# A change to a kernel

A Trainium2 kernel in raw Bass. Each change is traced through the code before it is run; then its result is given, and at the end why.

## The inputs

From the reference program:

~~~python
D_MODEL = 1024
BATCH = 1
SEQ = 256
DEPTH = 2
GRID_W = 64
CTX_LEN = 256
N_EVEN = (DEPTH + 1) // 2
N_ODD = DEPTH // 2
MIX_WIDTH = D_MODEL
DA_HEADS = 4
DA_DK = 64
DA_DV = 2 * DA_DK
MLA_HEADS = 4
MLA_NOPE = 128
MLA_ROPE = 64
MLA_V = 128
MLA_Q_LORA = 256
MLA_KV_LORA = 128
EV_IN = 3 * DA_HEADS * 2 * DA_DK + MLA_Q_LORA + MLA_KV_LORA + MLA_ROPE
NA_HEADS = 16
NA_DH = 64
NA_KH = 8
NA_KW = 16
D_FF = -(-8 * D_MODEL // (3 * 256)) * 256
ROPE_THETA = 10000.0
Q_BLOCK = 128
EPS = 1e-6
NEG_INF = -1e30
CHUNK = 64
PE_DIM = 256
M_HEADS = 4
M_DK = 256
M_DV = 256
M_QK = M_HEADS * M_DK
M_V = M_HEADS * M_DV
CONV_K = 4
R_HEADS = 4
R_DK = 256
R_DV = 512
R_QK = R_HEADS * R_DK
R_V = R_HEADS * R_DV
ROPE_BASE = 10000.0
D_FF_2 = 4 * D_MODEL
IN_SIZES = (M_QK, M_QK, M_V, M_V, M_HEADS, M_HEADS, R_QK, R_QK, R_V, R_V, D_MODEL, D_MODEL)
N_IN = M_QK * 2 + M_V * 2 + M_HEADS * 2 + R_QK * 2 + R_V * 2 + D_MODEL * 2
F_GATE_OFFSET = M_QK * 2 + M_V * 2 + M_HEADS
def setup_inputs(seed=0):
    out = dict(first_inputs(seed))
    for name, value in second_inputs(seed + 1).items():
        if name != "x":
            out[name + "_2"] = value
    return out
def setup_inputs(seed=0):
    import zlib
    import numpy as np
    out = dict(_drawn_inputs(seed))
    spreads = {}
    factors = {'da_q_g': 5.784,
     'da_k_g': 5.042,
     'da_lq1': 200.0,
     'da_lk1': 3.212,
     'da_lq2': 3.305,
     'mla_q_a_g': 8.0,
     'mla_kv_a_g': 5.48,
     'mla_q_g': 8.0,
     'mla_k_g': 8.0,
     'mla_kr_g': 8.0,
     'na_q_g': 8.0,
     'na_k_g': 8.0,
     'na_rpb': 5.832,
     'conv_b_2': 8.0,
     'm_norm_g_2': 3.234,
     'r_norm_g_2': 3.182,
     'b_ff2_2': 3.392,
     'norm3_g_2': 21.02,
     'b_ff1_2': 3.148}
    for name, (base, spread) in spreads.items():
        noise = np.random.default_rng([zlib.crc32(name.encode()), seed]).standard_normal(out[name].shape)
        drawn = base * np.exp(spread * noise) if base else spread * noise
        out[name] = __import__('jax').numpy.asarray(drawn.astype(out[name].dtype))
    for name, factor in factors.items():
        out[name] = (out[name] * factor).astype(out[name].dtype)
    return out
~~~

## The kernel

This version passes the check below. Parts that the changes do not touch are left out, as marked.

~~~python
from contextlib import ExitStack
import numpy as np
import concourse.bass as bass
from concourse import mybir
ALU = mybir.AluOpType
ACT = mybir.ActivationFunctionType
F32 = mybir.dt.float32
F32R = mybir.dt.float32r
AX_X = mybir.AxisListType.X
P = 128
D = 1024
KD = D // P
# ... lines 13 to 15 left out
DA_H, DA_DK, DA_DV = 4, 64, 128
ML_H, ML_NOPE, ML_ROPE, ML_V = 4, 128, 64, 128
ML_QL, ML_KVL = 256, 128
ML_QK = ML_NOPE + ML_ROPE
EV_IN = 3 * DA_H * 2 * DA_DK + ML_QL + ML_KVL + ML_ROPE
# ... lines 21 to 26 left out
R_H = 4
QK_SCALE = 1.0 / 16.0
NEG = -1e30
NC_ = 512
# ... lines 31 to 37 stand in the diff
REL_W = 2 * GRID_W - 1
COLS = [("cond", 2 * KD), ("mix_g", 2 * KD), ("ffn_g", 2 * KD), ("n1", 2 * KD), ("n2", 2 * KD), ("n3", 2 * KD),
# ... lines 40 to 46 stand in the diff
    for name, n in items:
        out[name] = (at, at + n)
        at += n
    return out, at
def tables():
    s, n = spans(TABS)
    t = np.zeros((P, n), np.float32)
# ... lines 54 to 59 stand in the diff
    ang = np.stack([(tok // GRID_W).astype(np.float32)[:, None] * inv,
                    (tok % GRID_W).astype(np.float32)[:, None] * inv], 1).astype(np.float32)
    by_tile = ang.reshape(TX, P, 2, half // 2).transpose(1, 0, 2, 3)
    put("cos", np.cos(by_tile))
    put("sin", np.sin(by_tile))
# ... lines 65 to 82 left out
        self.sem, self.name, self.plan, self.count = sem, name, plan, 0
    def now(self, *step, by=1):
        self.count += by
        self.plan[(self.name, step)] = self.count
        return self.sem, by
    def after(self, *step):
        return self.sem, self.plan.get((self.name, step), 1)
    def alias(self, *step):
        self.plan[(self.name, step)] = self.count
# ... lines 92 to 122 left out
def build_program(nc, plan, ins, out):
    x_d, ctx_d, chunks_d, cols_d, rows_d, tabs_d, modb_d, rel_d, brows_d, bgate_d, wgate_d, nrows_d, pT_d = ins
    ctx = ExitStack()
    with ctx:
        def sb(name, shape):
            return ctx.enter_context(nc.sbuf_tensor(name, shape, F32))
        def ev(name):
            return Event(ctx.enter_context(nc.semaphore(name)), name, plan)
# ... lines 131 to 150 left out
        X = place("X", 4 * D)[0][:, :].rearrange("p (t d) -> p t d", t=4)
# ... lines 152 to 154 left out
        SCR = place("SCR", 2048)[0]
        colt = place("colt", ncols)[0]
        rowt = place("rowt", nrows)[0]
        gt = rowt[0:4, 0:1280].rearrange("p (a t) -> p a t", a=5)
        tabt = place("tabt", ntabs)[0]
        wgate = place("wgate", 128)[0]
        wgh = place("wgate_hi", 128, F32R)[0]
        wgl = place("wgate_lo", 128, F32R)[0]
        pT = place("pT", 512)[0]
        bias_ = place("bias_ring", 2 * NC_)[0]
# ... lines 165 to 167 left out
        stat = place("stat", 216)[0]
        small = place("small", 64)[0]
# ... lines 170 to 173 left out
        ring = raw_[:, :].rearrange("p (s n) -> p s n", s=RING)
        w_hi = whi_[:, :].rearrange("p (s n) -> p s n", s=HI_RING)
        w_lo = wlo_[:, :].rearrange("p (s n) -> p s n", s=RING)
        PS = ctx.enter_context(nc.psum_tensor("PS", [P, 8, 512], F32))
        def col(name):
            return colt[:, cs[name][0]:cs[name][1]]
        def row(name):
            return rowt[:, rs[name][0]:rs[name][1]]
        def tab(name, parts=P):
            return tabt[0:parts, ts[name][0]:ts[name][1]]
        ident = tab("ident")
        def pair_of(t, n, k):
            return tuple(a[:, 0:k * n].rearrange("p (k t) -> p k t", k=k) for a in t)
        hT = {4: pair_of((xhi_, xlo_), 512, KD), 2: pair_of((xhi_, xlo_), 256, KD)}
# ... lines 188 to 190 left out
        z0 = big(0, 4 * EV_IN).rearrange("p (t c) -> p t c", t=4)
# ... lines 192 to 207 left out
        nk_ = big(2048, 4096).rearrange("p (t c) -> p t c", t=4)
        v["nv"] = big(6144, 4096).rearrange("p (t c) -> p t c", t=4)
        v["nqT"] = big(10240, 2048).rearrange("p (h t) -> p h t", h=8)
        v["nkT"] = free_a[:, :].rearrange("p (h t) -> p h t", h=8)
# ... lines 212 to 217 stand in the diff
        rg = big(0, 4096).rearrange("p (t c) -> p t c", t=2)
        conv_ins = [big(4096 + 1040 * i, 1036).rearrange("p (s t) -> p s t", s=4) for i in range(2)]
        rqkT = big(4096, 4096).rearrange("p (c t) -> p c t", c=16)
        rv = big(8192, 4096).rearrange("p (t c) -> p t c", t=2)
# ... lines 222 to 226 left out
        ymT = pair_of((bigr(4096, 2048), bigr(6144, 2048)), 256, 8)
        yrT = pair_of((bigr(0, 4096), bigr(8192, 4096)), 256, 16)
        merged = SCR[:, :].rearrange("p (t c) -> p t c", t=2)
        ffT = {l: pair_of((bigr(0, k * n), bigr(k * n, k * n)), n, k) for l, n, k in ((0, 512, 8), (1, 256, 22))}
# ... lines 231 to 236 stand in the diff
        bias_in = [ev(f"bias_in{i}") for i in range(2)]
        hi_ready, lo_ready = ev("hi_ready"), ev("lo_ready")
        shifted, pT_ready, wgate_ready = ev("shifted"), ev("pT_ready"), ev("wgate_ready")
        out_done = ev("out_done")
        vec_chain, act_chain = ev("vec_chain"), ev("act_chain")
        projected = ev("projected")
        stored = ev("stored")
        acted = ev("acted")
        turned = ev("turned")
        copied_v, copied_s = ev("copied_v"), ev("copied_s")
        x_ready, sums_ready, root_ready, normed = ev("x_ready"), ev("sums_ready"), ev("root_ready"), ev("normed")
        cond_ready, mod_rows, mod_turned = ev("cond_ready"), ev("mod_rows"), ev("mod_turned")
        mod_stored, mod_ready = ev("mod_stored"), ev("mod_ready")
        gate_diag, gates_bc = ev("gate_diag"), ev("gates_bc")
        lam_logit, lam_exp = ev("lam_logit"), ev("lam_exp")
        const_ready = ev("const_ready")
# ... lines 253 to 275 left out
                add(("mix", l), 8, tiles, parts(hT[4]), kind=("mod", 0))
# ... lines 277 to 303 left out
        def _(pe):
            reader = {}
            state = {"c": 0, "b": 0}
            split = []
            def claim(*banks):
                for b in banks:
                    if b in reader:
                        pe.wait_ge(*reader.pop(b))
            def take_raw(st, l):
                c = state["c"]
                state["c"] += 1
                plan.setdefault(("first chunk", st, l), c)
                pe.wait_ge(*w_in[c % RING].after(c))
                return c, ring[:, c % RING, :].rearrange("p (k n) -> p k n", k=KC)
            def take_chunk(st, l, k_tiles=KC):
# ... lines 319 to 328 stand in the diff
                mm.then_inc(*projected.now(st, l, j, g))
                plan[("last chunk", st, l, j)] = c
            def product(o, lhs, rhs, start, stop, group=False):
                more = dict(skip_group_check=True) if group else {}
                pe.matmul(o, lhs[0], rhs[0], start=start, stop=False, **more)
                pe.matmul(o, lhs[0], rhs[1], start=False, stop=False, **more)
# ... lines 335 to 341 stand in the diff
                        state["b"] += 1
                    for kg in range(-(-k_tiles // KC)):
                        if need and j == n0:
                            pe.wait_ge(*need(kg))
                        c, w = take_chunk(st, l)
                        for g in range(groups):
                            pair = (j * groups + g) % 2
                            if kg == 0:
                                claim(2 * pair, 2 * pair + 1)
                            for t in range(2):
                                for kt in range(KC * kg, min(KC * kg + KC, k_tiles)):
                                    mm = product(PS[:, 2 * pair + t, :], lhs(kt, 2 * g + t),
                                                 [a[:, kt - KC * kg, :] for a in w], kt == 0, kt == k_tiles - 1)
                            if kg == (k_tiles - 1) // KC:
                                ends(mm, c, st, l, j, g)
                                reader[2 * pair] = reader[2 * pair + 1] = freed.after(st, l, j, g)
# ... lines 358 to 363 stand in the diff
                        if need and j == n0:
                            pe.wait_ge(*need(kg))
                        c, w = take_chunk(st, l)
                        for g in range(groups):
                            pair = (j * groups + g) % 2
                            if kg == 0:
                                claim(2 * pair, 2 * pair + 1)
                            for s in range(4):
                                for kt in range(KC * kg, KC * kg + KC):
                                    mm = product(PS[:, 2 * pair + s // 2, (s % 2) * 256:(s % 2) * 256 + 256],
# ... lines 374 to 382 left out
            def turn(key, nb, tiles, src, width=P, ready=None):
                kind = copies[key][4]
                for b in range(nb):
                    claim(4 + b % 4)
                    for t in range(tiles):
                        if ready and b == 0:
                            pe.wait_ge(*ready(t))
                        mm = pe.transpose(PS[0:width, 4 + b % 4, t * P:(t + 1) * P], src(b, t), ident)
# ... lines 391 to 403 left out
            def norm(key, tiles):
                turn(key, KD, tiles, lambda b, t: xn[:, t, b * P:(b + 1) * P], ready=lambda t: normed.after(key, t))
                return copied(key)
            def attend(ph):
                us = units[ph]
                probT = probsT[ph].rearrange("p (b k) -> p b k", b=2)
                def scores(u):
# ... lines 411 to 414 left out
                    for i, mats in enumerate(d["scores"]):
                        for m, (a, b) in enumerate(mats):
                            mm = pe.matmul(PS[:, s + i, 0:d["nk"]], a, b, start=m == 0, stop=m == len(mats) - 1)
# ... lines 418 to 420 left out
                def turn_probs(u):
# ... lines 422 to 424 left out
                    for j in range(us[u]["nk"] // P):
                        keys = slice(j * P, (j + 1) * P)
                        if ph == "na":
                            mm = pe.matmul(PS[:, b, keys], probs[ph][:, slot, 0, keys], diag[:, u % 2, :],
                                           start=True, stop=True)
                        else:
                            prob = mix4[:, u % 2, :] if ph == "da" else probs[ph][:, slot, 0, :]
                            mm = pe.transpose(PS[:, b, keys], prob[:, keys], ident)
                    mm.then_inc(*probs_turned.now(ph, u))
                    reader[b] = probsT_ready.after(ph, u)
                def values(u):
# ... lines 436 to 440 left out
                    for j in range(n):
                        pT_, val = probT[:, u % 2, j * P:(j + 1) * P], d["value"][j]
                        lhs, rhs = (val, pT_) if ph == "na" else (pT_, val)
                        mm = pe.matmul(PS[:, b, 0:P], lhs, rhs, start=j == 0, stop=j == n - 1)
                    mm.then_inc(*attended.now(ph, u))
# ... lines 446 to 448 left out
                for u in range(len(us)):
                    if u + 2 < len(us):
                        scores(u + 2)
                    if u >= 1:
# ... lines 453 to 487 stand in the diff
                    pe.wait_ge(*gate_diag.after(l, n))
                    claim(b)
                    pe.matmul(PS[:, b, :], tab("ones"), G[:, n * 512:(n + 1) * 512],
                              start=True, stop=True).then_inc(*gates_bc.now(l, n))
                    reader[b] = acted.after("gates", l, n)
            def even_attention():
# ... lines 494 to 507 left out
                for st, first, k_tiles, width in (("uq", 0, 2, 384), ("ukv", 2, 1, 512)):
                    c, w = take_chunk(st, 0, 1)
                    for t in range(4):
                        pair = t % 2
                        claim(2 * pair, 2 * pair + 1)
                        for half in range(2):
                            for kt in range(k_tiles):
                                at = kt * 2 * width + half * width
                                mm = product(PS[:, 2 * pair + half, 0:width], tokens(cT)(first + kt, t),
# ... lines 517 to 529 left out
            def swiglu(l, tiles):
                g = tiles // 2
                need = norm(("ffn", l), tiles)
                n0 = 0
                for part, n in enumerate(FF_PARTS[l]):
                    project_feat("ffn_in", l, n, hT[tiles], g, n0=n0, need=need)
                    project_tok("ffn_out", l, 2, 2 * n, tokens(ffT[l]), g, n0=2 * part,
# ... lines 537 to 545 stand in the diff
            swiglu(0, 4)
            need = norm(("mix", 1), 4)
            project_tok("od_q", 1, 2, KD, tokens(hT[4]), 1, need=need)
            project_tok("od_kv", 1, 4, KD, tokens(hT[4]), 2)
# ... lines 550 to 558 left out
            def scores_pair(l, kind, h, qkT):
                b = 4 if kind == "m" else 4 + h % 2
                claim(b)
                for s in range(2):
                    cols = slice(0, 256) if s == 0 else slice(256, 384)
                    for j in range(2):
                        mm = pe.matmul(PS[:, b, cols], qkT[:, 8 + 2 * h + j, s * P:(s + 1) * P],
# ... lines 566 to 573 left out
            def values_pair(l, kind, h, val, dv):
# ... lines 575 to 577 left out
                for t in range(2):
                    blocks = [pb[:, 0:128]] if t == 0 else [pb[:, 128:256], pb[:, 256:384]]
                    for s, lhs in enumerate(blocks):
                        mm = pe.matmul(PS[:, 6 + t, 0:dv], lhs, val[:, s, h * dv:(h + 1) * dv],
# ... lines 582 to 588 left out
            for l in range(2):
# ... lines 590 to 637 left out
                for part in range(2):
                    project_feat("ff1", l, 4, hT[2], freed=ff_acted, n0=4 * part, need=need)
                    need = None
                    for nb in range(2):
# ... lines 642 to 644 left out
                        for kg in range(4):
# ... lines 646 to 650 left out
                            for t in range(2):
                                for kt in range(KC * kg, KC * kg + KC):
                                    mm = product(PS[:, 4 + 2 * nb + t, :], tokens(ff2T)(kt, t),
# ... lines 654 to 661 left out
                need = norm(("n3", l), 2)
# ... lines 663 to 665 left out
                for j in range(2):
                    claim(2 * j, 2 * j + 1)
                    for t in range(2):
                        for kt in range(2):
                            at = kt * 256 + t * P
                            mm = product(PS[:, 2 * j + t, :], [a[:, at:at + P] for a in pT2],
# ... lines 672 to 674 left out
                used(c)
            plan["split chunks"] = split
        @block.sync
        def _(sp):
            def first(st, l):
# ... lines 680 to 693 stand in the diff
                    sp.wait_ge(*projected.after("used", c - RING))
                if c == first("w_out", 1) + AHEAD:
                    for part in range(2):
                        if part == 0:
                            sp.wait_ge(*projected.after("od_kv", 1, 3, 1))
                        else:
                            sp.wait_ge(*turned.after("nak", 7))
                            sp.wait_ge(*copied_v.after("nak", 6))
                            sp.wait_ge(*copied_s.after("nak", 7))
                        heads = slice(part * 8, part * 8 + 8)
                        for t in range(TX):
                            for half in range(2):
                                row0 = NA_KH - 1 - (2 * t + half)
                                src = rel_d[:, heads, row0:row0 + NA_ROWS, :].rearrange("q h i c -> q h (i c)")
                                sp.dma_start(v["rel"][part][64 * half:64 * half + 64, t], src
                                             ).then_inc(*rel_in[part].now(by=16))
# ... lines 710 to 717 left out
                if ("bias", c - 2) in plan:
                    b = plan[("bias", c - 2)]
                    if b >= 2:
                        sp.wait_ge(*stored.after("bias", b - 2))
                    sp.dma_start(bias_ring[:, b % 2, :], brows_d[b:b + 1, :].partition_broadcast(P)
                                 ).then_inc(*bias_in[b % 2].now(b, by=16))
            sp.wait_ge(*x_ready.after("out"))
            sp.dma_start(out, xn[:, 0:2, :]).then_inc(*out_done.now(by=16))
            sp.wait_ge(out_done.sem, out_done.count)
        @block.gpsimd
        def _(pool):
            def diagonals(l):
                pool.wait_ge(*(mod_ready.after(0) if l == 0 else x_ready.after("ffn_out", 0)))
                for n, (kind, who, half) in enumerate(gate_list(l)):
                    k = kind * 8 + 4 * half
                    columns = modc[l][:, k:k + 4, who:who + 1].to_broadcast([P, 4, P])
# ... lines 734 to 763 stand in the diff
                    src = PS[0:width, 4 + b % 4, 0:tiles * P]
                    if kind == "plain":
                        if b % 2:
                            act.wait_ge(*turned.after(key, b))
                            act.activation(dst(b), src, ACT.Copy).then_inc(*copied_s.now(key, b))
                    elif kind == "parts":
                        act.wait_ge(*turned.after(key, b))
                        act.activation(dst(b)[0], src, ACT.Copy).then_inc(*copied_s.now(key, b))
                    elif kind[0] == "gain":
                        act.wait_ge(*turned.after(key, b))
                        act.activation(dst(b)[0], src, ACT.Copy, scale=gain_of(key, b)).then_inc(*copied_s.now(key, b))
                    else:
                        act.wait_ge(*shifted.after(key, b))
                        act.activation(dst(b)[0], SCR[:, 512 * (b % 4):512 * (b % 4) + tiles * P],
                                       ACT.Copy).then_inc(*copied_s.now(key, b))
            def norm(key, tiles, st=None, l=None, j0=0):
                for half in range(2):
                    if st:
                        split_for(st, l, j0 + half)
                    for t in range(tiles):
                        if st:
                            act.wait_ge(*x_ready.after(st, l, j0 + half, t // 2, t % 2))
                        cols = slice(512 * half, 512 * half + 512)
                        at = 12 * half + t
                        junk = xn[:, t, cols] if key == ("mix", 0) else SCR[:, 0:512]
                        link(act.activation(junk, X[:, t, cols], ACT.Square, accum_out=stat[:, at:at + 1]))
                        if half == 1:
                            link(act.activation(stat[:, 4 + t:5 + t], stat[:, 12 + t:13 + t], ACT.Sqrt,
                                                bias=stat[:, 16 + t:17 + t], scale=1.0 / D), root_ready, key, t)
                    if half == 0:
                        link(act.activation(stat[:, 16:16 + tiles], stat[:, 0:tiles], ACT.Identity, bias=eps,
                                            scale=1.0 / D))
                        act.activation(stat[:, 20:21], stat[:, 16:17], ACT.Sqrt)
                if key not in ("out", ("mix", 0)):
                    copy_turned(key)
# ... lines 799 to 802 left out
            def attend(ph):
# ... lines 804 to 815 left out
                def copy_probs(u):
                    act.wait_ge(*probs_turned.after(ph, u))
                    act.activation(probT[:, u % 2, 0:us[u]["nk"]], PS[:, attention_banks(ph, u)[1], 0:us[u]["nk"]],
                                   ACT.Copy).then_inc(*probsT_ready.now(ph, u))
# ... lines 820 to 825 left out
            def gates(l):
                for n in range(len(gate_list(l))):
                    act.wait_ge(*gates_bc.after(l, n))
                    act.activation(G[:, n * 512:(n + 1) * 512], PS[:, 5 + n % 3, :],
                                   ACT.Copy).then_inc(*acted.now("gates", l, n))
            def modulation(l, j0, n):
                for j in range(j0, j0 + n):
# ... lines 833 to 839 stand in the diff
                for j in range(11):
                    for g in range(tiles // 2):
                        pair = (j * (tiles // 2) + g) % 2
                        split_for("ffn_in", l, j)
                        act.wait_ge(*projected.after("ffn_in", l, j, g))
                        if j * (tiles // 2) + g >= 2:
                            jj, gg = divmod(j * (tiles // 2) + g - 2, tiles // 2)
                            act.wait_ge(*stored.after("hidden", l, jj, gg))
# ... lines 848 to 863 stand in the diff
            modulation(1, 0, 3)
            copy_turned("daq")
            copy_turned("dak")
            attend("da")
            root("cq", 4, 256)
# ... lines 869 to 875 left out
            modulation(1, 7, 2)
            root("mlak", 16, 128)
            modulation(1, 9, 1)
            copy_turned("qn")
# ... lines 880 to 886 stand in the diff
            swiglu(0, 4)
            norm(("mix", 1), 4, "ffn_out", 0, 4)
            split_for("od_q", 1, 1)
            root("naq", 32, 64)
            split_for("od_kv", 1, 1)
# ... lines 892 to 898 left out
            def in_place(st, l, n, buf, func, n0=0):
                for j in range(n0, n0 + n):
                    split_for(st, l, j)
                    act.wait_ge(*stored.after(st, l, j, 0))
# ... lines 903 to 988 left out
        def _(dve):
            def link(ins, e=vec_chain, *key):
                ins.then_inc(*e.now(*key))
                dve.wait_ge(e.sem, e.count)
            def copy_turned(key):
                nb, tiles, width, dst, kind = copies[key]
                def shift(b):
                    dve.wait_ge(*turned.after(key, b))
                    k, m = kind[1], modc[key[1]]
                    for i in range(tiles // 2):
                        at = 512 * (b % 4) + 256 * i
                        ins = dve.tensor_scalar(SCR[:, at:at + 256], PS[:, 4 + b % 4, 256 * i:256 * i + 256],
                                                m[:, (k + 1) * 8 + b, i:i + 1], m[:, k * 8 + b, i:i + 1],
                                                ALU.mult, ALU.add)
                    ins.then_inc(*shifted.now(key, b))
                for b in range(nb):
                    src = PS[0:width, 4 + b % 4, 0:tiles * P]
                    if kind == "plain":
                        if b % 2 == 0:
                            dve.wait_ge(*turned.after(key, b))
                            dve.tensor_copy(dst(b), src).then_inc(*copied_v.now(key, b))
                        continue
                    if kind[0] == "mod":
                        if b == 0:
                            shift(0)
                        if b + 1 < nb:
                            shift(b + 1)
                    dve.wait_ge(*copied_s.after(key, b))
                    hi, lo = dst(b)
                    if kind == "parts":
                        ins = dve.tensor_tensor(lo, src, hi.bitcast(F32), ALU.subtract)
                    elif kind[0] == "gain":
                        ins = dve.scalar_tensor_tensor(lo, src, gain_of(key, b), hi.bitcast(F32), ALU.mult, ALU.subtract)
                    else:
                        ins = dve.tensor_tensor(lo, SCR[:, 512 * (b % 4):512 * (b % 4) + tiles * P], hi.bitcast(F32),
                                                ALU.subtract)
                    ins.then_inc(*copied_v.now(key, b))
            def split(pair, src):
                link(dve.tensor_copy(pair[0], src))
                return dve.tensor_tensor(pair[1], src, pair[0].bitcast(F32), ALU.subtract)
            def norm(key, tiles):
                for t in range(tiles):
                    dve.wait_ge(*root_ready.after(key, t))
                    link(dve.reciprocal(stat[:, 8 + t:9 + t], stat[:, 4 + t:5 + t]))
                    dve.tensor_scalar(xn[:, t, :], X[:, t, :], stat[:, 8 + t:9 + t], None,
                                      ALU.mult).then_inc(*normed.now(key, t))
                if key not in ("out", ("mix", 0)):
                    copy_turned(key)
# ... lines 1037 to 1069 left out
            def attend(ph):
# ... lines 1071 to 1099 left out
                def outs(u):
                    d, b = us[u], attention_banks(ph, u)[2]
                    if ph == "na":
                        part, k, q = d["out"]
# ... lines 1104 to 1122 left out
            def modulation(l, part):
                if l == 0:
                    dve.wait_ge(*modb_in.after())
                j0 = sum(MOD_PARTS[l][:part])
                n = MOD_PARTS[l][part]
                dve.wait_ge(*mod_turned.after(l, j0 + n - 1))
                m = modc[l][:, 4 * j0:4 * (j0 + n), :]
# ... lines 1130 to 1138 stand in the diff
                         *((mod_ready, l) if kind == 4 else (vec_chain,)))
            def gated_add(st, l, j, g, pair, gate_of, xs):
                tmp = SCR[:, 1024:2048].rearrange("p (t n) -> p t n", t=2)
                dve.tensor_tensor(tmp[:, 0], PS[:, 2 * pair, :], gate_of[0], ALU.mult).then_inc(*vec_chain.now())
                dve.tensor_tensor(tmp[:, 1], PS[:, 2 * pair + 1, :], gate_of[1],
                                  ALU.mult).then_inc(*stored.now(st, l, j, g))
                dve.wait_ge(vec_chain.sem, vec_chain.count)
                dve.tensor_tensor(xs[:, 0], xs[:, 0], tmp[:, 0], ALU.add).then_inc(*x_ready.now(st, l, j, g, 0))
                dve.wait_ge(stored.sem, stored.count)
# ... lines 1148 to 1156 left out
            def store(st, l, n, groups, dst, n0=0):
                for j in range(n0, n0 + n):
                    for g in range(groups):
                        pair = (j * groups + g) % 2
                        o = dst(j, g)
                        dve.wait_ge(*projected.after(st, l, j, g))
                        dve.tensor_copy(o, pair_view(pair)[:, :, 0:o.shape[2]]).then_inc(*stored.now(st, l, j, g))
            def swiglu(l, tiles):
                g_n = tiles // 2
                norm(("ffn", l), tiles)
                n0 = 0
                for part, n in enumerate(FF_PARTS[l]):
                    for j in range(n0, n0 + n):
                        for g in range(g_n):
# ... lines 1171 to 1175 left out
                            split([a[:, k:k + 2, g * 256:(g + 1) * 256] for a in ffT[l]],
                                  s.rearrange("p (s t) -> p s t", s=2)).then_inc(*stored.now("hidden", l, j, g))
                    n0 += n
                    residual("ffn_out", l, 2, g_n, [gate(l, 5, g) for g in range(g_n)], 2 * part)
            def add_mask(part):
                dve.wait_ge(*rel_in[part].after())
# ... lines 1182 to 1203 stand in the diff
                rope(halves(qk[:, t]), t, squares)
            link(dve.memset(small[:, 16:17], 0.0), pre_turn, "da")
            modulation(1, 0)
            copy_turned("daq")
            copy_turned("dak")
# ... lines 1209 to 1239 left out
            link(dve.tensor_scalar(xn[:, :, 0:512], xn[:, :, 0:512], 1.0 - LAM_INIT, None, ALU.mult), y_ready, "ev", 0)
# ... lines 1241 to 1263 left out
            def biased(st, l, n, dst, n0=0, first_bank=0):
                for j in range(n0, n0 + n):
# ... lines 1266 to 1271 left out
                    ins = dve.tensor_tensor(dst(j), PS[:, bank:bank + 2, :], br, ALU.add)
                    ins.then_inc(*stored.now(st, l, j, 0))
                    stored.alias("bias", b)
            def layer_norms(l, key, h_buf, width, gain, gate_buf):
# ... lines 1276 to 1285 left out
                for t in range(2):
                    ins = dve.tensor_tensor(h_buf[t], h_buf[t], gain, ALU.mult)
                link(ins)
                dve.wait_ge(*tok_acted.after("mo" if key == "hm" else "rg", l, R_H * width // 512 - 1, 0))
                for t in range(2):
                    ins = dve.tensor_tensor(h_buf[t], h_buf[t], gate_buf[:, t, :], ALU.mult)
# ... lines 1292 to 1294 left out
            for l in range(2):
# ... lines 1296 to 1311 left out
                for j in range(4):
                    dve.wait_ge(*tap_ready.after(l, j))
                    for k in range(1, 4):
                        for s in range(4):
# ... lines 1316 to 1318 left out
                            ins = dve.scalar_tensor_tensor(o, conv_ins[j % 2][:, s, k:k + 256], wk, o, ALU.mult, ALU.add)
# ... lines 1320 to 1415 left out
                for j in range(2):
                    dve.wait_ge(*projected.after("w_out2", l, j, 0))
                    xs = X[:, 0:2, j * 512:(j + 1) * 512]
                    for t in range(2):
                        ins = dve.tensor_tensor(xs[:, t], xs[:, t], PS[:, 2 * j + t, :], ALU.add)
# ... lines 1421 to 1448 left out
def weight_chunks(w):
    k, n = w.shape
    kg, nb = -(-k // (KC * P)), -(-n // NC_)
    full = np.zeros((kg * KC * P, nb * NC_), w.dtype)
    full[:k, :n] = w
    return full.reshape(kg, KC, P, nb, NC_).transpose(3, 0, 2, 1, 4).reshape(nb * kg, P, CHUNK)
# ... lines 1455 to 1459 left out
def paired(w):
    g, u = w[:, :D_FF], w[:, D_FF:]
    return np.stack([g.reshape(-1, D_FF // 256, 256), u.reshape(-1, D_FF // 256, 256)], 2).reshape(w.shape)
def feature_cols(a):
    return a.reshape(-1, a.shape[-1] // P, P).transpose(2, 0, 1).reshape(P, -1)
# ... lines 1465 to 1473 stand in the diff
        chunks.append(weight_chunks(i["w_out"][l]))
        n0 = 0
        for n in FF_PARTS[l]:
            chunks += [weight_chunks(paired(i["ffn_w_in"][l])[:, 512 * n0:512 * (n0 + n)]),
                       weight_chunks(i["ffn_w_out"][l][256 * n0:256 * (n0 + n)])]
# ... lines 1479 to 1513 left out
def kernel(**inputs):
# ... lines 1515 to 1517 left out
    plan = {}
    for _ in range(2):
        nc = bacc.Bacc("TRN2", target_bir_lowering=False, num_devices=1, dynamic_dma_scratch_size=2048)
        ins = [nc.dram_tensor(n + "_in", a.shape, F32, kind="ExternalInput").ap() for n, a in zip(NAMES, arrays)]
# ... lines 1522 to 1525 left out
~~~

## The check

Each version is built for the chip and then run in the instruction-level simulator with its race detector on. The run must end, and the outputs must be finite and agree with the reference within bounds. A version can fail by a data race, a semaphore race, a deadlock, NaN or inf, wrong values, a read of memory that it has not written, or a refusal by the build. The simulator fills memory that was never written with NaN and refuses most reads of bytes that still belong to an earlier tile.

## Change 1, to the kernel above

~~~diff
--- before.py
+++ after.py
@@ -31,7 +31,9 @@
 KC = 4
 CHUNK = KC * NC_
 FF_PARTS = ((4, 4, 3), (11,))
-MOD_PARTS = ((12,), (3, 4, 3, 2))
+MOD_PARTS = ((4, 8), (3, 4, 3, 2))
+MOD_BANKS = 3
+EARLY_TABS = 130
 RING = 4
 HI_RING = 3
 AHEAD = HI_RING - 1
@@ -40,7 +42,7 @@
         ("b_mqk", 32), ("b_rqk", 32), ("conv_w", 128), ("conv_b", 32), ("b_ff1", 64)]
 ROWS = [("da_q_g", 64), ("da_k_g", 64), ("lq", 128), ("lk", 128), ("da_out_g", 128), ("mla_q_a_g", 256),
         ("mla_kv_a_g", 128), ("mla_q_g", 192), ("mla_k_g", 128), ("mla_kr_g", 64), ("na_q_g", 64), ("na_k_g", 64)]
-TABS = [("ident", 128), ("cos", 64), ("sin", 64), ("cosT", 256), ("sinT", 256), ("decay", 4 * 384), ("mask", 384),
+TABS = [("ident", 128), ("sel_c", 2), ("cos", 64), ("sin", 64), ("cosT", 256), ("sinT", 256), ("decay", 4 * 384), ("mask", 384),
         ("ones", 128), ("sel_h", 4 * 128), ("na_mask", GRID_W)]
 def spans(items):
     at, out = 0, {}
@@ -54,6 +56,7 @@
     def put(name, a):
         t[:a.shape[0], s[name][0]:s[name][1]] = a.reshape(a.shape[0], -1)
     put("ident", np.eye(P))
+    put("sel_c", np.arange(P)[:, None] % 32 == np.arange(2)[None, :])
     tok = np.arange(SEQ)
     half = DA_DK // 2
     inv = (np.float32(10000.0) ** (-np.arange(0, half, 2, dtype=np.float32) / np.float32(half))).astype(np.float32)
@@ -212,6 +215,7 @@
         v["rel"] = [free_b[:, :].rearrange("p (t h k) -> p t h k", t=2, h=NA_H // 2),
                     big(2048, 4096).rearrange("p (t h k) -> p t h k", t=2, h=NA_H // 2)]
         diag = bias_[:, 288:544].rearrange("p (b k) -> p b k", b=2)
+        cond = bias_[:, 544:800].rearrange("p (k c) -> p k c", c=32)
         yT_na = pair_of((xnr_[:, 0:2048], xnr_[:, 2048:4096]), 256, 8)
         units = attention_units(v)
         mqkT = big(0, 4096).rearrange("p (c t) -> p c t", c=16)
@@ -231,6 +235,7 @@
         ff2T = pair_of((bigr(0, 4096), bigr(4096, 4096)), 256, 16)
         pT2 = (bigr(0, 512), bigr(512, 512))
         cols_in = ev("cols_in")
+        ident_in = ev("ident_in")
         tab_in, x_in, rel_in, wgate_in = ev("tab_in"), ev("x_in"), [ev("rel_in0"), ev("rel_in1")], ev("wgate_in")
         modb_in, nrows_in, pT_in = ev("modb_in"), ev("nrows_in"), ev("pT_in")
         w_in = [ev(f"w_in{i}") for i in range(RING)]
@@ -319,10 +324,10 @@
                 c = state["c"]
                 state["c"] += 1
                 plan.setdefault(("first chunk", st, l), c)
+                hi_slot = len(split) % HI_RING
                 split.append(c)
                 pe.wait_ge(*lo_ready.after(c))
-                n = CHUNK // k_tiles
-                return c, tuple(a.rearrange("p (k n) -> p k n", k=k_tiles) for a in (w_hi[:, c % HI_RING, :], w_lo[:, c % RING, :]))
+                return c, tuple(a.rearrange("p (k n) -> p k n", k=k_tiles) for a in (w_hi[:, hi_slot, :], w_lo[:, c % RING, :]))
             def used(c):
                 projected.alias("used", c)
             def ends(mm, c, st, l, j, g=0):
@@ -335,7 +340,7 @@
                 return pe.matmul(o, lhs[1], rhs[0], start=False, stop=stop, **more)
             def tokens(pair):
                 return lambda kt, t: tuple(a[:, kt, t * P:(t + 1) * P] for a in pair)
-            def project_tok(st, l, n, k_tiles, lhs, groups=1, freed=stored, n0=0, biased=False, need=None):
+            def project_tok(st, l, n, k_tiles, lhs, groups=1, freed=stored, n0=0, biased=False, need=None, between=None):
                 for j in range(n0, n0 + n):
                     if biased:
                         plan[("bias", state["c"])] = state["b"]
@@ -358,6 +363,8 @@
                             elif g == groups - 1:
                                 mm.then_inc(*projected.now(("chunk", c)))
                         used(c)
+                        if between:
+                            between(2 * j + kg)
             def project_feat(st, l, n, rhs, groups=1, freed=stored, n0=0, need=None):
                 for j in range(n0, n0 + n):
                     for kg in range(2):
@@ -453,35 +460,37 @@
                         values(u - 1)
                     turn_probs(u)
                 values(len(us) - 1)
+            def mod_columns(l, j):
+                b = 5 + j % MOD_BANKS
+                claim(b)
+                for kg in range(2):
+                    c, w = take_raw("mod", l)
+                    for kt in range(4):
+                        mm = pe.matmul(PS[32 * kt:32 * kt + 32, b, :], cond[:, 4 * kg + kt, :], w[:, kt, :],
+                                       start=kg == 0, stop=kg == 1, skip_group_check=True)
+                    mm.then_inc(*projected.now("mod", l, j, kg))
+                    used(c)
+                reader[b] = mod_rows.after(l, j)
+            def mod_turn(l, j):
+                claim(4)
+                pe.wait_ge(*mod_rows.after(l, j))
+                for s in range(4):
+                    at = 8 * j + 2 * s
+                    mm = pe.matmul(PS[:, 4, at:at + 2], SCR[:, (j % 4) * 512 + s * P:(j % 4) * 512 + s * P + P],
+                                   tab("sel_c"), start=True, stop=True)
+                mm.then_inc(*mod_turned.now(l, j))
             def modulation(l, part):
-                if l == 0:
-                    pe.wait_ge(*cond_ready.after())
-                cond = small[:, 0:16].rearrange("p (k c) -> p k c", c=2)
-                def turn_rows(j):
-                    if (l, j) == (0, 0):
-                        pe.wait_ge(*tab_in.after())
-                    pe.wait_ge(*mod_rows.after(l, j))
-                    for s in range(4):
-                        at = 8 * j + 2 * s
-                        mm = pe.transpose(PS[:, 4, at:at + 2], SCR[0:2, (j % 4) * 512 + s * P:(j % 4) * 512 + s * P + P],
-                                          ident[0:2, 0:2])
-                    mm.then_inc(*mod_turned.now(l, j))
                 j0 = sum(MOD_PARTS[l][:part])
-                claim(4)
                 for j in range(j0, j0 + MOD_PARTS[l][part]):
-                    claim(j % 4)
-                    for kg in range(2):
-                        c, w = take_raw("mod", l)
-                        for kt in range(4):
-                            mm = pe.matmul(PS[0:2, j % 4, :], cond[:, 4 * kg + kt, :], w[:, kt, :],
-                                           start=kg == 0 and kt == 0, stop=kg == 1 and kt == 3)
-                        mm.then_inc(*projected.now("mod", l, j, kg))
-                        used(c)
-                    reader[j % 4] = mod_rows.after(l, j)
+                    mod_columns(l, j)
                     if j > j0:
-                        turn_rows(j - 1)
-                turn_rows(j)
+                        mod_turn(l, j - 1)
+                mod_turn(l, j)
                 reader[4] = mod_stored.after(l, part)
+            def mod_between(i):
+                if i:
+                    mod_turn(0, MOD_PARTS[0][0] + i - 1)
+                mod_columns(0, MOD_PARTS[0][0] + i)
             def gates(l):
                 for n in range(len(gate_list(l))):
                     b = 5 + n % 3
@@ -537,9 +546,14 @@
                                 need=lambda kg: stored.after("hidden", l, n0 + min(2 * kg + 2, n) - 1, g - 1))
                     n0 += n
                     need = None
+            pe.wait_ge(*cond_ready.after())
+            pe.wait_ge(*ident_in.after())
             modulation(0, 0)
             need = norm(("mix", 0), 4)
-            project_tok("ev_in", 0, 4, KD, tokens(hT[4]), 2, need=need)
+            project_tok("ev_in", 0, 4, KD, tokens(hT[4]), 2, need=need, between=mod_between)
+            mod_turn(0, 11)
+            reader[4] = mod_stored.after(0, 1)
+            pe.wait_ge(*tab_in.after())
             even_attention()
             turn("y0", KD, 4, lambda b, t: xn[:, t, b * P:(b + 1) * P], ready=lambda t: y_ready.after("ev", 0))
             project_tok("w_out", 0, 2, KD, tokens(hT[4]), 2, need=copied("y0"))
@@ -680,14 +694,15 @@
                 return plan.get(("first chunk", st, l), -9)
             sp.dma_start(colt[:, :], cols_d).then_inc(*cols_in.now(by=16))
             sp.dma_start(ring[:, 0, :], chunks_d[0]).then_inc(*w_in[0].now(0, by=16))
-            sp.dma_start(tabt[:, :], tabs_d).then_inc(*tab_in.now(by=16))
-            sp.dma_start(rowt[:, :], rows_d.partition_broadcast(P)).then_inc(*tab_in.now(by=16))
+            sp.dma_start(tabt[:, 0:EARLY_TABS], tabs_d[:, 0:EARLY_TABS]).then_inc(*ident_in.now(by=16))
             sp.dma_start(mod_bias, modb_d).then_inc(*modb_in.now(by=16))
-            n_bias = 0
             for c in range(1, n_chunks):
-                if c == 8:
+                if c == 2:
                     sp.dma_start(X[:, 0:2, :], x_d).then_inc(*x_in.now(by=16))
                     sp.dma_start(X[:, 2:4, :], ctx_d).then_inc(*x_in.now(by=16))
+                if c == 2 * MOD_PARTS[0][0] + 3:
+                    sp.dma_start(tabt[:, EARLY_TABS:], tabs_d[:, EARLY_TABS:]).then_inc(*tab_in.now(by=16))
+                    sp.dma_start(rowt[:, :], rows_d.partition_broadcast(P)).then_inc(*tab_in.now(by=16))
                     sp.dma_start(wgate[:, :], wgate_d).then_inc(*wgate_in.now(by=16))
                     sp.dma_start(bgate[:, :, :], bgate_d).then_inc(*wgate_in.now(by=16))
                 if c >= RING:
@@ -734,30 +749,35 @@
                     pool.tensor_tensor(G[:, n * 512:(n + 1) * 512].rearrange("p (k d) -> p k d", k=4),
                                        ident.unsqueeze(1).to_broadcast([P, 4, P]), columns,
                                        ALU.mult).then_inc(*gate_diag.now(l, n))
-            for c in plan["split chunks"]:
+            for i, c in enumerate(plan["split chunks"]):
                 if c == plan.get(("first chunk", "uq", 0)):
                     diagonals(0)
                 if c == plan.get(("first chunk", "w_out", 1)):
                     diagonals(1)
                 pool.wait_ge(*hi_ready.after(c))
-                pool.tensor_tensor(w_lo[:, c % RING, :], ring[:, c % RING, :], w_hi[:, c % HI_RING, :].bitcast(F32),
+                pool.tensor_tensor(w_lo[:, c % RING, :], ring[:, c % RING, :], w_hi[:, i % HI_RING, :].bitcast(F32),
                                    ALU.subtract).then_inc(*lo_ready.now(c))
         @block.scalar
         def _(act):
             def link(ins, e=act_chain, *key):
                 ins.then_inc(*e.now(*key))
                 act.wait_ge(e.sem, e.count)
-            chunks_left = list(plan["split chunks"])
-            def split_to(c):
-                while c is not None and chunks_left and chunks_left[0] <= c:
-                    n = chunks_left.pop(0)
+            chunks = plan["split chunks"]
+            place_of = {c: i for i, c in enumerate(chunks)}
+            state = {"split": 0}
+            def split_to(last):
+                while state["split"] < min(last + 1, len(chunks)):
+                    i = state["split"]
+                    n = chunks[i]
+                    state["split"] += 1
                     act.wait_ge(*w_in[n % RING].after(n))
-                    if n >= HI_RING:
-                        act.wait_ge(*projected.after("used", n - HI_RING))
-                    act.activation(w_hi[:, n % HI_RING, :], ring[:, n % RING, :], ACT.Copy).then_inc(*hi_ready.now(n))
+                    if i >= HI_RING:
+                        act.wait_ge(*projected.after("used", chunks[i - HI_RING]))
+                    act.activation(w_hi[:, i % HI_RING, :], ring[:, n % RING, :], ACT.Copy).then_inc(*hi_ready.now(n))
+            def split_before(st, l):
+                split_to(place_of[plan["first chunk", st, l]] + AHEAD - 1)
             def split_for(st, l, j):
-                c = plan.get(("last chunk", st, l, j))
-                split_to(c if c is None else c + AHEAD)
+                split_to(place_of[plan["last chunk", st, l, j]] + AHEAD)
             def copy_turned(key):
                 nb, tiles, width, dst, kind = copies[key]
                 for b in range(nb):
@@ -833,7 +853,7 @@
                     act.wait_ge(*projected.after("mod", l, j, 1))
                     if j >= 4:
                         act.wait_ge(*mod_turned.after(l, j - 4))
-                    act.activation(SCR[0:2, (j % 4) * 512:(j % 4) * 512 + 512], PS[0:2, j % 4, :],
+                    act.activation(SCR[:, (j % 4) * 512:(j % 4) * 512 + 512], PS[:, 5 + j % MOD_BANKS, :],
                                    ACT.Copy).then_inc(*mod_rows.now(l, j))
             def swiglu(l, tiles):
                 norm(("ffn", l), tiles, "w_out", l)
@@ -848,16 +868,21 @@
                         act.activation(SCR[:, pair * 512:pair * 512 + 512], PS[:, 2 * pair, :],
                                        ACT.Silu).then_inc(*unit_acted.now("ffn_in", l, j, g))
             act.wait_ge(*cols_in.after())
-            act.activation(small[:, 0:16], col("cond"), ACT.Silu).then_inc(*cond_ready.now())
+            act.wait_ge(*const_ready.after())
+            act.activation(cond[:, :, 0:2], col("cond").rearrange("p (k c) -> p k c", c=2),
+                           ACT.Silu).then_inc(*cond_ready.now())
+            act.wait_ge(*x_in.after())
+            norm(("mix", 0), 4)
+            modulation(0, 0, MOD_PARTS[0][0])
+            split_before("ev_in", 0)
+            copy_turned(("mix", 0))
+            act.wait_ge(*copied_v.after(("mix", 0), 7))
+            first_ev = place_of[plan["first chunk", "ev_in", 0]]
+            for i in range(MOD_PARTS[0][1]):
+                split_to(first_ev + i + AHEAD)
+                modulation(0, MOD_PARTS[0][0] + i, 1)
             act.wait_ge(*lam_logit.after())
             act.activation(small[:, 20:22], small[:, 18:20], ACT.Exp).then_inc(*lam_exp.now())
-            modulation(0, 0, 9)
-            act.wait_ge(*const_ready.after())
-            act.wait_ge(*x_in.after())
-            norm(("mix", 0), 4)
-            modulation(0, 9, 3)
-            split_to(plan.get(("first chunk", "ev_in", 0), -AHEAD) + AHEAD - 1)
-            copy_turned(("mix", 0))
             split_for("ev_in", 0, 3)
             gates(0)
             root("da", 64, 64)
@@ -880,7 +905,7 @@
             copy_turned("qr")
             copy_turned("kn")
             attend("mla")
-            split_to(plan.get(("first chunk", "w_out", 0), -AHEAD) + AHEAD - 1)
+            split_before("w_out", 0)
             root("dao", 16, 128)
             modulation(1, 10, 2)
             copy_turned("y0")
@@ -1130,9 +1155,9 @@
                 bias = mod_bias[:, l, 4 * j0:4 * (j0 + n)].unsqueeze(2).to_broadcast([P, 4 * n, 2])
                 link(dve.tensor_tensor(m, PS[:, 4, 8 * j0:8 * (j0 + n)].rearrange("p (k c) -> p k c", c=2), bias, ALU.add),
                      mod_stored, l, part)
-                if part + 1 < len(MOD_PARTS[l]):
-                    return
                 for kind, name in ((1, "mix_g"), (4, "ffn_g")):
+                    if not j0 <= 2 * kind + 1 < j0 + n:
+                        continue
                     m = modc[l][:, kind * 8:kind * 8 + 8, :]
                     g = col(name)[:, l * 8:l * 8 + 8].unsqueeze(2).to_broadcast([P, 8, 2])
                     link(dve.scalar_tensor_tensor(m, m, 1.0, g, ALU.add, ALU.mult),
@@ -1182,22 +1207,25 @@
                 rel = v["rel"][part].rearrange("p t h (i c) -> p (t h i) c", i=NA_ROWS)
                 link(dve.tensor_tensor(rel, rel, bc(tab("na_mask"), [P, rel.shape[1], GRID_W]), ALU.add))
             dve.memset(small[:, 60:61], 1.0)
+            dve.memset(cond, 0.0)
             link(dve.memset(eps, EPS), const_ready)
             dve.wait_ge(*cols_in.after())
+            norm(("mix", 0), 4)
+            modulation(0, 0)
+            copy_turned(("mix", 0))
             dve.wait_ge(*tab_in.after())
-            link(dve.tensor_tensor(SCR[:, 0:128], row("lq"), row("lk"), ALU.mult))
-            link(dve.tensor_reduce(small[:, 18:20], SCR[:, 0:128].rearrange("p (a d) -> p a d", a=2), AX_X, ALU.add),
+            dve.wait_ge(*wgate_in.after())
+            split((wgh[:, :], wgl[:, :]), wgate[:, :]).then_inc(*wgate_ready.now())
+            lam_product = stat[:, 0:128]
+            link(dve.tensor_tensor(lam_product, row("lq"), row("lk"), ALU.mult))
+            link(dve.tensor_reduce(small[:, 18:20], lam_product.rearrange("p (a d) -> p a d", a=2), AX_X, ALU.add),
                  lam_logit)
+            store("ev_in", 0, 4, 2, lambda j, g: z0[:, 2 * g:2 * g + 2, j * 512:min(j * 512 + 512, EV_IN)])
+            dve.wait_ge(stored.sem, stored.count)
             dve.wait_ge(*lam_exp.after())
             link(dve.tensor_tensor(small[:, 22:23], small[:, 21:22], small[:, 20:21], ALU.subtract))
             link(dve.tensor_scalar(neg_lam, small[:, 22:23], -LAM_INIT, None, ALU.add))
-            norm(("mix", 0), 4)
-            dve.wait_ge(*wgate_in.after())
-            split((wgh[:, :], wgl[:, :]), wgate[:, :]).then_inc(*wgate_ready.now())
-            modulation(0, 0)
-            copy_turned(("mix", 0))
-            store("ev_in", 0, 4, 2, lambda j, g: z0[:, 2 * g:2 * g + 2, j * 512:min(j * 512 + 512, EV_IN)])
-            dve.wait_ge(stored.sem, stored.count)
+            modulation(0, 1)
             qk = z0[:, :, 0:1024].rearrange("p t (g d) -> p t g d", d=64)
             group_rms("da", qk, squares, [(0, 8, row("da_q_g")), (8, 16, row("da_k_g"))])
             for t in range(TX):
@@ -1465,9 +1493,14 @@
 def lay_out(i):
     chunks = []
     mod = [weight_chunks(i["mod_w"][1])[2 * sum(MOD_PARTS[1][:n]):2 * sum(MOD_PARTS[1][:n + 1])] for n in range(4)]
+    mod_0, ev_in = weight_chunks(i["mod_w"][0]), weight_chunks(i["ev_w_in"][0])
     for l in range(2):
         if l == 0:
-            chunks += [weight_chunks(i["mod_w"][0]), weight_chunks(i["ev_w_in"][0]), mod[0], mod[1],
+            n0 = 2 * MOD_PARTS[0][0]
+            chunks.append(mod_0[:n0])
+            for n in range(MOD_PARTS[0][1]):
+                chunks += [ev_in[n:n + 1], mod_0[n0 + 2 * n:n0 + 2 * n + 2]]
+            chunks += [mod[0], mod[1],
                        flat_chunk(i["mla_w_uq"][0]), flat_chunk(i["mla_w_ukv"][0]), mod[2], mod[3]]
         else:
             chunks.append(weight_chunks(i["od_w_in"][0]))
~~~

### Trace

1. The hunks, in order.
 - Constants: `MOD_PARTS[0]` becomes (4, 8). `MOD_BANKS = 3` and `EARLY_TABS = 130` are new, and a `sel_c` table of 2 columns follows `ident`.
 - New view `cond = bias_[:, 544:800]` and new event `ident_in`.
 - `take_chunk`: the `w_hi` slot is now the index in `split` modulo 3. `w_lo` stays at `c % RING`.
 - `project_tok` gains `between`.
 - `mod_columns` uses banks 5 to 7 and four partition quadrants. `mod_turn` multiplies SCR rows by `sel_c` into bank 4. `mod_between` interleaves them with `ev_in`.
 - SP: X loads at c == 2, late tables, rows and wgate at c == 11.
 - Pool and ACT index the hi ring by place. ACT's `split_to` takes a place, with `split_before` and `split_for` on top.
 - ACT and DVE start order changes, `lam_product` moves from SCR to `stat`, and `modulation` runs on DVE per kind.
 - `lay_out` interleaves `ev_in` and `mod_0`.

2. Tables. ident is 128 wide and `sel_c` 2, so `EARLY_TABS` = 130 covers both. `ident_in` is awaited by PE before any use of either. `cos`, `ones` and the rest come with `tab_in`, awaited by PE before `even_attention` and by DVE before `row("lq")`. Pool reads only `ident`, after `mod_ready`, which follows PE's wait. Closed.

3. `cond`. Are columns 2 to 31 of each k written? DVE issues `dve.memset(cond, 0.0)` before the `const_ready` memset. ACT waits `const_ready`, writes `cond[:, :, 0:2]`, and PE waits `cond_ready`. DVE's queue is strict FIFO as the Trainium skill's PSUM page says, so the later memset's increment covers the earlier one. The view takes 256 of the 1024 columns and starts where `diag` ends at 544. The hidden views of `bias_` cannot be checked.

4. Sums. `mod_columns` writes PS[32kt:32kt+32] for kt 0 to 3 with `start=kg == 0`. Does a start in quadrant 1 spoil quadrant 0? The Trainium skill's PSUM page puts the cleared region at one bank by the quadrants written, so each quadrant's kg=1 product adds to its own kg=0 product. ACT copies all 128 rows, all written. `mod_turn` contracts with `p % 32 == c`, adding the four partial rows. Values hold.

5. `MOD_PARTS` on DVE. l=0: kind 1 needs 2*1+1 = 3, inside [0,4). Kind 4 needs 9, inside [4,12). l=1: 3 falls in [3,7) and 9 in [7,10). Each kind is scaled once, after its columns are stored. Closed.

6. SCR. ACT's rows 0 to 3 are read by PE before `mod_turned(0,3)`, which DVE awaits before `shift` writes SCR. Rows 4 on are written after `act.wait_ge(*copied_v.after(("mix", 0), 7))`, DVE's last SCR read. `lam_product` is in `stat`, after `norm` on DVE. `modulation(1, 0, 3)` rewrites slots 0 to 2 only after `gates(0)`, which needs PE past `mod_turn(0, 11)`. Closed.

7. Chunk numbering. `EV_IN` = 1536+256+128+64 = 1984, so 4 column blocks by 2 = 8 chunks. Layout: mod_0 at 0..7. Then for n = 0..7, `ev_in` at 8+3n and mod_0 at 9+3n and 10+3n, ending at 31. Then `mod[0]`, 3 columns = 6 chunks, 32..37. `mod[1]`, 4 columns = 8 chunks, 38..45. Then uq 46, ukv 47. Modulation chunks use `take_raw` and are not in `split`. Thus `chunks[0..7]` = 8, 11, 14, 17, 20, 23, 26, 29 and `chunks[8]` = 46, `chunks[9]` = 47.

8. Slots. w_hi by place: PE, Pool and ACT all use the same i % 3, and ACT waits `projected.after("used", chunks[i - HI_RING])`. w_lo for 8, 11, 14, 17 is slot 0, 3, 2, 1. An earlier tenant of a slot is at most c-4, which SP's `used` wait retired before loading c. Closed.

9. Start order. ACT runs `norm`, `modulation(0, 0, 4)`, then `split_before("ev_in", 0)`, which goes to place 0+2-1 = 1, chunk 11. SP loads 11 after used(7). That is PE's last chunk of `modulation(0, 0)`, whose bank claim needs `mod_rows(0, 0)`, already issued by ACT. X was loaded at c == 2, before any `used` wait. No cycle here.

10. ACT's loop: `for i in range(8): split_to(first_ev + i + AHEAD)`, with first_ev = 0 and AHEAD = 2, followed by `modulation(0, 4 + i, 1)`. i=0: place 2, chunk 14, which needs used(10), the second chunk of mod column 4. PE can do that before ACT copies that column, since `claim` of bank 6 waits only on the mix turn's reader. i=3: place 5, chunk 23, needs used(19), the second chunk of column 7. PE reaches it after `mod_turn(0, 6)`, whose rows ACT copied at i=2. i=5: place 7, chunk 29, needs used(25), the second of column 9; `mod_turn(0, 8)` before it uses rows from i=4. All proceed.

11. i=6: the bound is min(9, len(chunks)), so place 8 is split, that is chunk 46. Can chunk 46 be in the ring then? ACT executes `act.wait_ge(*w_in[n % RING].after(n))` with n = 46: `w_in[2]` at 16 × 12 = 192. SP issues load 46 only after `sp.wait_ge(*projected.after("used", c - RING))`, used(42). Chunk 42 is the 11th of mod layer 1, column 5, kg 0.

12. Can PE get to chunk 42 without ACT? After `ev_in` chunk 29, `mod_between(7)` calls `mod_turn(0, 10)`, which executes `pe.wait_ge(*mod_rows.after(l, j))`. Those rows are `modulation(0, 4 + 6, 1)` on ACT, issued after the wait of step 11. PE stops there with chunk 29 its last used, SP stops near chunk 34, and ACT waits for 46. The cycle is ACT on `w_in`, SP on `projected`, PE on `mod_rows`, and ACT again. No timing enters.

13. Could the plan's values soften it? `w_in[46 % 4]` counts its own slot's loads, so 192 is met only by chunk 46's load. Any hidden split use before uq could not help either, since layout positions 32 to 45 are modulation chunks and SP loads in order. The old `split_to` compared chunk numbers, so "last chunk + 2" stopped short of chunk 46. Places skip over the 16 raw chunks 30 to 45.

14. Weighing. Values, banks and SCR ordering hold on the printed lines. The look-ahead by place across the raw chunks stalls on every schedule, at ACT's i=6 trip, before any output. The forecast is a deadlock.

Verdict before the run: it deadlocks (chance of passing: 4 in 100).

### Result

The version deadlocked.

~~~text
DeadlockException: Deadlock detected!
simulate(): machine quiescent with 35 timeline(s) still parked — deadlock:
  core 0 I-14821: parked on SemWait { wait: SyncWait { sync_type: semaphore, id: 124, ant_name: Some("projected"), wait_mode: sem_ge_imm, wait_value: Some(35), wait_reg: None }, receive_overhead_ns: 0 }
  core 0 I-15558: parked on SemWait { wait: SyncWait { sync_type: semaphore, id: 138, ant_name: Some("mod_ready"), wait_mode: sem_ge_imm, wait_value: Some(1), wait_reg: None }, receive_overhead_ns: 35 }
  core 0 I-16253: parked on SemWait { wait: SyncWait { sync_type: semaphore, id: 112, ant_name: Some("w_in2"), wait_mode: sem_ge_imm, wait_value: Some(192), wait_reg: None }, receive_overhead_ns: 4 }
[cut]
~~~

## Trying a fix

Steps 11 to 13 found it: `w_in2` at 192 is ACT's wait for chunk 46; `projected` at 35 is SP's `used(30)`, guarding load 34; `mod_ready` is Pool's in `diagonals(0)`. `split_for("ev_in", 0, 3)` repeats the slip with place 9, so both look-aheads need bounds.

~~~diff
--- before.py
+++ after.py
@@ -778,5 +778,6 @@
                 split_to(place_of[plan["first chunk", st, l]] + AHEAD - 1)
             def split_for(st, l, j):
-                split_to(place_of[plan["last chunk", st, l, j]] + AHEAD)
+                c = plan["last chunk", st, l, j]
+                split_to(sum(n <= c + AHEAD for n in chunks) - 1)
             def copy_turned(key):
                 nb, tiles, width, dst, kind = copies[key]
@@ -880,5 +881,5 @@
             first_ev = place_of[plan["first chunk", "ev_in", 0]]
             for i in range(MOD_PARTS[0][1]):
-                split_to(first_ev + i + AHEAD)
+                split_to(first_ev + min(i + AHEAD, MOD_PARTS[0][1] - 1))
                 modulation(0, MOD_PARTS[0][0] + i, 1)
             act.wait_ge(*lam_logit.after())
~~~

The loop now ends at place 7, chunk 29, and `split_for` again stops at chunk c + AHEAD, so neither waits for 46 before layer 1's modulation rows. The hi ring slots stay numbered by place, and chunk numbers in `chunks` ascend, so the count gives a valid place. The remaining risk lies in what the stall hid: the new banks, `cond` inside `bias_`, `lam_product` in `stat`, and left-out calls that likely split chunk 46. These weigh moderately against a pass. Chance of passing: 77 in 100.

The patched version passed the check.

The run confirms that bounding both look-aheads ends the stall; the patched version was not run on a chip. The patch cures the fault. It adds no wait, only leaves splits behind raw chunks, that of chunk 46 among them, to later calls in ACT's order, and keeps the interleaving, the new banks and the hi ring slots by place. The two hunks were run together, so the new count in `split_for` is not proven by itself. The call that splits chunk 46 in the patched version stands in left-out lines, so its place in ACT's order cannot be checked here.

## Why change 1 failed

The deciding rule is in the code: ACT, SP and PE each run in order, so a wait closes a cycle when what it waits for depends on work that the same engine issues after it. Before the change, `split_to` compared chunk numbers, and unsplit modulation chunks used up the distance. In the old layout the last `ev_in` chunk was 31, so a look-ahead of 2 ended at 33, short of the next split chunk, 46. A chip would hang too, since the Trainium skill's page on debugging hangs lists unsatisfiable waits as a cause.

The trace in hindsight. The forecast was right, by the right cause; steps 11 and 12 decided it. Step 10's claim about the reader of bank 6 rests partly on left-out lines of the turn. The failing run settles the stall only; the pass of the patched version supports steps 2 to 8 on values and ordering. The trace did not follow `split_for("ev_in", 0, 3)`, a later stall of the same kind that the failing run never reached.

To carry over. When a prefetch distance changes from chunk numbers to places in a filtered list, write out the chunk behind each place up to the last trip. Check that every chunk whose use its load waits for, here up to c - RING, can be retired without work the waiting engine issues later.
